# A change to a kernel

A Trainium2 kernel in raw Bass. Each change is traced through the code before it is run; then its result is given, and at the end why.

## The inputs

From the reference program:

~~~python
D_MODEL = 1024
BATCH = 1
SEQ = 1024
DEPTH = 1
DEC_BATCH = 8
DEC_SEQ = 4
PAST_LEN = 1024
PAGE_SIZE = 128
HEAD_DIM = 64
MIX_W = D_MODEL
ATT_W = MIX_W // 2
SB_HEADS = ATT_W // HEAD_DIM
SB_BIAS_INIT = -7.0
CONV_CH = MIX_W - ATT_W
CONV_WIDTH = 31
IN_W = 3 * ATT_W + 2 * CONV_CH
Q_BLOCK = 128
N_EXPERTS = 16
N_EXPERT_GROUPS = 4
EXPERTS_PER_GROUP = N_EXPERTS // N_EXPERT_GROUPS
TOP_K = 2
D_EXPERT = D_MODEL // 2
EPS = 1e-6
kernel_name = 'hymba_stickbreak_conformer_moe_step'
_drawn_inputs = setup_inputs
def setup_inputs(seed: int = 0) -> dict:
    key = jax.random.key(seed)
    ks = jax.random.split(key, 32)
    f32 = jnp.float32
    n_pages = PAST_LEN // PAGE_SIZE
    n_used = DEC_BATCH * n_pages
    n_pool = n_used + n_used // 4
    nrm = lambda k, shape, s: jax.random.normal(k, shape, f32) * s
    page_table = jax.random.permutation(ks[5], n_pool)[:n_used].reshape(DEC_BATCH, n_pages).astype(jnp.int32)
    return {
        'x_prompt': nrm(ks[0], (BATCH, SEQ, D_MODEL), 1.0),
        'x_sample': nrm(ks[1], (DEC_BATCH, DEC_SEQ, D_MODEL), 1.0),
        'cache_k': nrm(ks[2], (DEPTH, n_pool, PAGE_SIZE, SB_HEADS, HEAD_DIM), 1.0),
        'cache_v': nrm(ks[3], (DEPTH, n_pool, PAGE_SIZE, SB_HEADS, HEAD_DIM), 1.0),
        'state_conv': nrm(ks[4], (DEPTH, DEC_BATCH, CONV_WIDTH - 1, CONV_CH), 0.5),
        'page_table': page_table,
        'c_prompt': nrm(ks[6], (BATCH, D_MODEL), 1.0),
        'c_sample': nrm(ks[7], (DEC_BATCH, D_MODEL), 1.0),
        'w_ada': nrm(ks[8], (DEPTH, D_MODEL, 6 * D_MODEL), 0.5 * D_MODEL ** -0.5),
        'b_ada': nrm(ks[9], (DEPTH, 6 * D_MODEL), 0.02),
        'norm_mix': 1.0 + nrm(ks[10], (DEPTH, D_MODEL), 0.05),
        'norm_ffn': 1.0 + nrm(ks[11], (DEPTH, D_MODEL), 0.05),
        'w_in': nrm(ks[12], (DEPTH, D_MODEL, IN_W), D_MODEL ** -0.5),
        'q_norm': 1.0 + nrm(ks[13], (DEPTH, HEAD_DIM), 0.05),
        'k_norm': 1.0 + nrm(ks[14], (DEPTH, HEAD_DIM), 0.05),
        'sb_bias': SB_BIAS_INIT + nrm(ks[25], (DEPTH, SB_HEADS), 0.1),
        'conv_w': nrm(ks[15], (DEPTH, CONV_WIDTH, CONV_CH), CONV_WIDTH ** -0.5),
        'conv_b': nrm(ks[16], (DEPTH, CONV_CH), 0.02),
        'conv_ln_g': 1.0 + nrm(ks[17], (DEPTH, CONV_CH), 0.05),
        'conv_ln_b': nrm(ks[18], (DEPTH, CONV_CH), 0.02),
        'w_out': nrm(ks[19], (DEPTH, MIX_W, D_MODEL), MIX_W ** -0.5),
        'w_router': nrm(ks[20], (D_MODEL, N_EXPERTS), D_MODEL ** -0.5),
        'b_router': nrm(ks[21], (N_EXPERTS,), 0.01),
        'w_gate': nrm(ks[22], (DEPTH, N_EXPERTS, D_MODEL, D_EXPERT), D_MODEL ** -0.5),
        'w_up': nrm(ks[23], (DEPTH, N_EXPERTS, D_MODEL, D_EXPERT), D_MODEL ** -0.5),
        'w_down': nrm(ks[24], (DEPTH, N_EXPERTS, D_EXPERT, D_MODEL), D_EXPERT ** -0.5),
    }
def setup_inputs(seed=0):
    import zlib
    import numpy as np
    out = dict(_drawn_inputs(seed))
    spreads = {}
    factors = {'cache_k': 7.533,
     'cache_v': 5.912,
     'q_norm': 8.0,
     'sb_bias': 6.979,
     'conv_b': 5.156,
     'conv_ln_g': 4.128,
     'conv_ln_b': 8.0}
    for name, (base, spread) in spreads.items():
        noise = np.random.default_rng([zlib.crc32(name.encode()), seed]).standard_normal(out[name].shape)
        drawn = base * np.exp(spread * noise) if base else spread * noise
        out[name] = jnp.asarray(drawn.astype(out[name].dtype))
    for name, factor in factors.items():
        out[name] = (out[name] * factor).astype(out[name].dtype)
    return out
~~~

## The kernel

This version passes the check below. Parts that the changes do not touch are left out, as marked.

~~~python
from contextlib import ExitStack
import concourse.bass as bass
from concourse import mybir
F32 = mybir.dt.float32
BF16 = mybir.dt.bfloat16
I32 = mybir.dt.int32
ALU = mybir.AluOpType
ACT = mybir.ActivationFunctionType
AX_X = mybir.AxisListType.X
P = 128
EPS = 1e-6
NEG = -1.0e30
# ... lines 13 to 25 left out
def decoder_step(nc, x_prompt, x_sample, cache_k, cache_v, state_conv, page_table, c_prompt, c_sample,
# ... lines 27 to 33 left out
    NPOOL, PAGE, H, HD = cache_k.shape[1:]
    NPG = page_table.shape[1]
    PAST = NPG * PAGE
    AW = H * HD
# ... lines 38 to 42 left out
    KD = D // P
# ... lines 44 to 46 left out
    NPAIR = H // 2
    NCH = CC // P
    NCHUNK = w_in.shape[2] // 512
# ... lines 50 to 63 left out
    qT_d = nc.dram_tensor("qT_d", [NPAIR, P, SEQ], F32).ap()
    kT_d = nc.dram_tensor("kT_d", [NPAIR, P, SEQ], F32).ap()
# ... lines 66 to 79 left out
    with ctx:
# ... lines 81 to 90 left out
        identf = sb("identf", [P, P])
        identb = sb("identb", [P, P], BF16)
        causal = sb("causal", [P, P], BF16)
        before = sb("before", [P, P], BF16)
# ... lines 95 to 107 left out
        qTs = sb("qTs", [P, NPAIR, NS])
        kTs = sb("kTs", [P, NPAIR, NS])
# ... lines 110 to 151 left out
        bank = ctx.enter_context(nc.psum_tensor("bank", [P, 8, 512], F32))
# ... lines 153 to 201 left out
        O0 = 24576 - NPAIR * TOK
        oT = big[:, O0:].rearrange("p (c n) -> p c n", c=NPAIR)
# ... lines 204 to 214 left out
        q_bd = xt[:, 0, :].rearrange("p (b c n) -> p b c n", b=DB, c=NPAIR)
        strip_sum = sb("strip_sum", [P, P])
        own_rows = sb("own_rows", [P, NS])
        kT = mid[:, 0:NPAIR * PAST].rearrange("p (c n) -> p c n", c=NPAIR)
        k_pg = [v[:, n0 + g * AW:n0 + (g + 1) * AW]
                for v, n0 in ((big, 15368), (mid, NPAIR * PAST)) for g in range(NPG // 2)]
# ... lines 221 to 331 left out
        names = ("c_in const_in pool_const c_sig c_silu cT_ps cT_sb st_ps st_sb ada_used rows_done late_used "
# ... lines 333 to 336 left out
                 "kt_ps kt_act qbd_done s_mm s_keep s_sig eq_ready s_scan s_a s_at s_at_sb s_pv s_o_all s_o_ps s_o "
# ... lines 338 to 341 left out
        S = {n: sem(n) for n in names}
# ... lines 343 to 356 left out
        MM_ALL = NCHUNK * NTP + 2
# ... lines 358 to 367 left out
        k_in = ada_in
        turned = 3 * NPAIR * NTP
        early_pass = {"e_z": (S["qk_mm"], turned), "e_exp": (S["keep_done"], turned), "e_mask": (S["scan_done"], turned),
                      "e_rank": (S["a_done"], turned), "e_sel": (S["at_ps"], turned), "e_hot": (S["at_sb"], turned),
                      "e_hot32": (S["kt_act"], DB * NPG), "e_slots": (S["kt_ps"], 8 + DB * NPG), "e_col": (S["qbd_done"], 1),
# ... lines 373 to 381 left out
        K0 = 16
        w_in_in = [sem(f"w_in_in{i}") for i in range(NCHUNK)] + [S["w_attn_in"], S["w_conv_in"], S["x1_st"]]
# ... lines 384 to 398 left out
        def late_chunks(t, n):
            w, k = divmod(NCHUNK * (t - 1) + n, KD + 1)
# ... lines 401 to 410 left out
        def settle(eng):
            eng.sem_inc(settled, 1)
        def stage_pair(eng, pair):
            s = pair % 2
            eng.dma_start(stage[:, s, 0, :], qT_d[pair]).then_inc(stage_in[s], 16)
            eng.dma_start(stage[:, s, 1, :], kT_d[pair]).then_inc(stage_in[s], 16)
            eng.dma_start(stage[:, s, 2, :].rearrange("p (b n) -> p b n", b=NTP),
                          vp_out[:, pair * P:(pair + 1) * P].rearrange("(b p) n -> p b n", p=P))\
                .then_inc(stage_in[s], 16)
        block = ctx.enter_context(nc.Block())
        QB_ORDER = [qb for i in range(NTP // 2) for qb in (NTP - 1 - i, i)]
        U = NPAIR * NTP
        CYCLES = U // 2
        assert NTP == 8 and NPG == 8 and DB == 8 and CYCLES == 2 * DB and KS == 2 * PAGE
        def unit(u):
            return u // NTP, QB_ORDER[u % NTP]
        def keys(u):
            return (QB_ORDER[u % NTP] + 1) * P
        SUB = [(u, b0, min(b0 + 4, QB_ORDER[u % NTP] + 1)) for u in range(U)
               for b0 in range(QB_ORDER[u % NTP] // 4 * 4, -1, -4)]
        assert all([SUB[3 * c + i][0] for i in range(3)] == [2 * c, 2 * c, 2 * c + 1] for c in range(CYCLES))
        def subs_before(u):
            return sum(k < u for k, _, _ in SUB)
        PAGES = {c: (list(range(8)) if c == 0 else list(range(4 * (c + 1), 4 * (c + 2))) if c + 1 < CYCLES else [])
                 for c in range(CYCLES)}
        ROUND = []
        for c in range(CYCLES):
            if c >= 1:
                ROUND += [("a", 2 * (3 * c - 1) + h) for h in range(2)]
            ROUND += [("k", n) for n in PAGES[c][0:2]]
            ROUND += [("a", 2 * (3 * c) + h) for h in range(2)]
            ROUND += [("k", n) for n in PAGES[c][2:]]
            ROUND += [("a", 2 * (3 * c + 1) + h) for h in range(2)]
            if c == CYCLES - 2:
                ROUND += [("m", 0)]
        ROUND += [("a", 2 * (3 * CYCLES - 1) + h) for h in range(2)]
        TURN_BANK = {item: 4 + i % 2 for i, item in enumerate(ROUND)}
        @block.sync
        def _(sp):
            n_const = [0]
            def const(dst, src):
                n_const[0] += 16
                sp.dma_start(dst, src).then_inc(S["const_in"], 16)
            def load_bias(w):
                sp.dma_start(brow[:, w % 2, :], bass.AP(b_ada.tensor, w * D, [[AC, 4], [0, NS], [1, AC]]))\
                    .then_inc(brow_in[w % 2], 16)
            def load_early(hf, w, kh):
                g = 2 * w + kh
                if hf == 1:
                    sp.wait_ge(S["ada_used"], 4 * g + 4)
                c0 = w * D + 512 * hf
                sp.dma_start(ada[:, w, 4 * kh:4 * kh + 4, :],
                             w_ada[0, 512 * kh:512 * kh + 512, c0:c0 + 512].rearrange("(k p) n -> p k n", p=P))\
                    .then_inc(ada_in[4 * hf + g], 16)
            def load_late(n):
                w, k = 2 + n // KD, n % KD
                if n >= NLBUF:
                    sp.wait_ge(S["late_used"], n - NLBUF + 1)
                sp.dma_start(ada_late_sb[:, n % NLBUF, :], w_ada[0, k * P:(k + 1) * P, w * D:(w + 1) * D])\
                    .then_inc(late_in[n % NLBUF], 16)
            def load_w_in(k):
                sp.dma_start(w_in_sb[:, k, :], w_in[0, k * P:(k + 1) * P, :]).then_inc(w_in_in[k], 16)
            def load_first_x(t):
                sp.dma_start(xt[:, t % 2, :], xp[t * P:(t + 1) * P, :]).then_inc(x_in[t % 2], 16)
            load_early(0, 0, 0)
            sp.dma_start(c9[0:1, :], c_prompt).then_inc(S["c_in"], 16)
            sp.dma_start(c9[1:1 + DB, :], c_sample).then_inc(S["c_in"], 16)
            sp.dma_start(early_row[:, 0:2 * D], b_ada[0:1, 0:2 * D]).then_inc(S["mod1_in"], 16)
            sp.dma_start(early_row[:, 2 * D:3 * D], norm_mix[0:1, :]).then_inc(S["mod1_in"], 16)
            load_early(0, 0, 1)
            load_first_x(0)
            load_early(0, 1, 0)
            load_early(0, 1, 1)
            for k in range(KD // 2):
                load_w_in(k)
            for w in range(2):
                for kh in range(2):
                    load_early(1, w, kh)
            load_first_x(1)
            for k in range(KD // 2, KD):
                load_w_in(k)
            sp.wait_ge(S["h_ready"], 1)
            load_first_x(2)
            const(taps_in[0:CW, :], conv_w[0])
            const(taps_in[CW:CW + 1, :], conv_b)
            const(taps_in[CW + 1:CW + 2, :], conv_ln_g)
            const(taps_in[CW + 2:CW + 3, :], conv_ln_b)
            half_b = DB // 2
            for j in range(2):
                const(state_in[0:half_b * TAIL, j, :],
                      state_conv[0, j * half_b:(j + 1) * half_b].rearrange("b n c -> (b n) c"))
            const(bb[:, :], bass.AP(sb_bias.tensor, 0, [[0, P], [1, H]]))
            for j in range(4):
                const(bs[NS * j:NS * (j + 1), :], bass.AP(sb_bias.tensor, 0, [[1, H], [0, DS], [1, 1]]))
            const(pt[:, :], page_table.rearrange("b g -> (b g)").rearrange("(a n) -> a n", a=1))
            const(wr[:, :, :], w_router.rearrange("(k p) e -> p k e", p=P))
            const(br[:, :], bass.AP(b_router.tensor, 0, [[0, P], [1, E]]))
            const(qkw[:, 0, :], bass.AP(q_norm.tensor, 0, [[0, P], [1, HD]]))
            const(qkw[:, 1, :], bass.AP(k_norm.tensor, 0, [[0, P], [1, HD]]))
            assert n_const[0] == 16 * N_CONST
            sp.wait_ge(S["modT_ps"], 2)
            for n in range(NLBUF):
                load_late(n)
            def load_x(t):
                s = t % 2
                sp.wait_ge(S["h_ready"], t - 1)
                if t < NTP:
                    sp.dma_start(xt[:, s, :], xp[t * P:(t + 1) * P, :]).then_inc(x_in[s], 16)
                elif t == NTP:
                    sp.dma_start(xt[0:NS, s, :], xs).then_inc(x_in[s], 16)
            def store_kv(t):
                s = t % 2
                sp.wait_ge(S["qk_done"], t + 1)
                sp.dma_start(kp_out[t * P:(t + 1) * P, :], qk_t[:, s, AW:]).then_inc(kv_st[s], 16)
                sp.wait_ge(S["v_done"], t + 1)
                sp.dma_start(vp_out[t * P:(t + 1) * P, :], v_t[:, s, :]).then_inc(kv_st[s], 16)
                if t == NTP - 1:
                    sp.dma_start(new_conv_prompt[0, 0], glu_t[P - TAIL:P, s, :]).then_inc(kv_st[s], 16)
            def store_turned(t):
                sp.wait_ge(S["q_sb"], t + 1)
                sp.dma_start(qT_d.rearrange("c p n -> p c n")[:, :, t * P:(t + 1) * P],
                             qT_t.rearrange("p (c n) -> p c n", c=NPAIR)).then_inc(S["qkT_st"], 16)
                sp.wait_ge(S["k_sb"], t + 1)
                sp.dma_start(kT_d.rearrange("c p n -> p c n")[:, :, t * P:(t + 1) * P],
                             kT_t.rearrange("p (c n) -> p c n", c=NPAIR)).then_inc(S["qkT_st"], 16)
            def stage_first():
                n = SEQ - P
                sp.wait_ge(S["w_in_read"], N0["w_in_read"] + 1)
                sp.wait_ge(kv_st[0], 32 * (NTP // 2))
                sp.wait_ge(kv_st[1], 32 * (NTP // 2 - 1))
                sp.wait_ge(S["qkT_st"], 32 * (NTP - 1))
                sp.dma_start(stage[:, 0, 1, 0:n], kT_d[0, :, 0:n]).then_inc(stage_in[0], 16)
                sp.dma_start(stage[:, 0, 0, 0:n], qT_d[0, :, 0:n]).then_inc(stage_in[0], 16)
                sp.dma_start(stage[:, 0, 2, 0:n].rearrange("p (b n) -> p b n", b=NTP - 1),
                             vp_out[0:n, 0:P].rearrange("(b p) n -> p b n", p=P)).then_inc(stage_in[0], 16)
            def store_sample():
                s = NTP % 2
                sp.wait_ge(S["qk_done"], NT)
                sp.dma_start(ks_out.rearrange("b (j n) -> j b n", j=4), smp_qk[:, P:2 * P]).then_inc(kv_st[s], 16)
                sp.wait_ge(S["v_done"], NT)
                sp.dma_start(vs_out.rearrange("b (j n) -> j b n", j=4), smp_v).then_inc(kv_st[s], 16)
                for j in range(4):
                    sp.dma_start(bass.AP(new_conv_sample.tensor, (TAIL - DS) * CC + j * P,
                                         [[TAIL * CC, DB], [CC, DS], [1, P]]),
                                 smp_glu[NS * j:NS * (j + 1), :]).then_inc(S["conv_st"], 16)
            def store_mods(w):
                sp.wait_ge(S["late_rows"], w - 1)
                dst = mods_d[w - 2] if w < NADA - 1 else g2_d
                sp.dma_start(dst.rearrange("b (j n) -> j b n", j=4), mrow[:, w % 2, :])\
                    .then_inc(rows_stored[w % 2], 16)
            def pages_of(b):
                return [sp.value_load(pt[0:1, bass.ds(b * NPG + g, 1)], min_val=0, max_val=NPOOL - 1) for g in range(NPG)]
            def load_keys(b, pages):
                for g in range(NPG):
                    sp.wait_ge(S["kt_ps"], 8 * b + g + 1)
                    sp.dma_start(k_pg[g], ck[bass.ds(pages[g], 1), :, :].rearrange("a p n -> (a p) n"))\
                        .then_inc(k_in[g], 16)
            def load_values(b, pages):
# ... lines 569 to 574 left out
            for t in range(NT):
# ... lines 576 to 580 left out
                loads = [[m + NLBUF for m in late_chunks(t, n) if m + NLBUF < NLATE * KD] for n in range(NCHUNK)]
# ... lines 582 to 593 left out
                for n in range(1, NCHUNK):
# ... lines 595 to 634 left out
            for k in range(KD):
                sp.dma_start(w_out_sb[:, k, :], w_out[0, k * P:(k + 1) * P, :])\
                    .then_inc(S[("w_attn_in", "w_conv_in")[k // NPAIR]], 16)
# ... lines 638 to 741 left out
        def _(pool):
            c = Chain(pool, S["pool_c"])
            c.put(pool.memset(identf[:, :], 0.0))
# ... lines 745 to 755 left out
            for m in (identf, identb):
                ins = pool.affine_select(out=m[:, :], in_=m[:, :], compare_op=ALU.not_equal, fill=1.0, base=0,
                                         pattern=[[-1, P]], channel_multiplier=1)
                if m is identf:
# ... lines 760 to 776 left out
            for j in range(4):
                c.wait()
                own = strip_sum[:, 0:NS]
                c.put(pool.tensor_copy(own, identf[:, 0:NS]) if j == 0 else
                      pool.tensor_tensor(own, own, identf[:, NS * j:NS * (j + 1)], ALU.add))
# ... lines 782 to 784 left out
            for p in range(NPAIR):
                r0 = NS * p + 2 * DS * p
                c.put(pool.tensor_copy(own_rows[:, 2 * DS * p:2 * DS * (p + 1)], identf[:, r0:r0 + 2 * DS]))
# ... lines 788 to 945 left out
        def _(act):
# ... lines 947 to 967 left out
            def evac_hT(t, halves=(0, 1)):
# ... lines 969 to 971 left out
                if t >= 2:
                    act.wait_ge(S["mm_chunk"], NCHUNK * (t - 1))
# ... lines 974 to 1013 left out
            def evac_sample_qk():
                act.wait_ge(S["post_ps"], 3 * NT)
                for j, (dst, done) in enumerate(((qTs, "q_sb"), (kTs, "k_sb"))):
                    nc.scalar.activation(dst[:, :, :], bank[:, 5 + j, 0:P].rearrange("p (k n) -> p k n", k=NPAIR),
# ... lines 1018 to 1025 left out
            for t in range(NTP):
# ... lines 1027 to 1029 left out
                act.wait_ge(S["mm_chunk"], NCHUNK * t + 2)
# ... lines 1031 to 1039 left out
                act.wait_ge(S["mm_chunk"], NCHUNK * t + 4)
# ... lines 1041 to 1045 left out
                act.wait_ge(S["mm_chunk"], NCHUNK * t + 5)
# ... lines 1047 to 1093 left out
            def evac_aT(i):
# ... lines 1095 to 1097 left out
                for h in range(2):
                    act.wait_ge(S["at_ps"], 2 * i + h + 1)
                    nc.scalar.activation(aT[u % 2][h][:, b0 * P:b1 * P], bank[:, TURN_BANK["a", 2 * i + h], 0:(b1 - b0) * P],
                                         ACT.Copy).then_inc(S["at_sb"], 1)
            def evac_page(n):
# ... lines 1103 to 1105 left out
                act.wait_ge(S["kt_ps"], 8 + n + 1)
                act.wait_ge(S["s_mm"], n // NPG)
                g = n % NPG
                nc.scalar.activation(kT[:, :, g * P:(g + 1) * P],
                                     bank[:, TURN_BANK["k", n], :].rearrange("p (c n) -> p c n", c=NPAIR),
# ... lines 1111 to 1135 left out
            for c in range(CYCLES):
# ... lines 1137 to 1152 left out
                for n in PAGES[c][0:2]:
# ... lines 1154 to 1156 left out
                for n in PAGES[c][2:]:
# ... lines 1158 to 1300 left out
        def _(pe):
            pe.wait_ge(S["pool_const"], 1)
            pe.wait_ge(S["c_silu"], 1)
            for k in range(KD):
                mm = pe.transpose(bank[:, 0, k * 16:k * 16 + 1 + DB], c9[:, k * P:(k + 1) * P],
                                  identf[0:1 + DB, 0:1 + DB])
# ... lines 1307 to 1322 left out
            def turn_rows(hf):
                pe.wait_ge(S["rows_done"], hf + 1)
                if hf == 1:
                    pe.wait_ge(S["modT_sb"], 1)
                for w in range(2):
                    mm = pe.transpose(bank[:, 7, w * P:(w + 1) * P], mrow[:, w, hf * P:(hf + 1) * P], identf[:, :])
                mm.then_inc(S["modT_ps"], 1)
# ... lines 1330 to 1337 left out
                        mm = pe.matmul(bank[NS * j:NS * (j + 1), 5 * hf, w * P:(w + 1) * P], cT[:, k, :],
                                       ada[:, w, k, j * P:(j + 1) * P], start=False, stop=(k == KD - 1))
                    mm.then_inc(S["ada_used"], 1)
            def ada_late(n):
                w, k = 2 + n // KD, n % KD
                if k == 0:
                    pe.wait_ge(S["late_rows" if w >= 3 else "v_done"], w - 2 if w >= 3 else 1)
                pe.wait_ge(late_in[n % NLBUF], 16 * (n // NLBUF) + 16)
                ada_block(2, ada_late_sb[:, n % NLBUF, :], k).then_inc(S["late_used"], 1)
            def turn_h(t):
                pe.wait_ge(S["h_ready"], t + 1)
                if t >= 1:
                    pe.wait_ge(S["hT_sb"], 2 * t)
                if t >= 2:
                    pe.wait_ge(S["q_sb"], t - 1)
                    pe.wait_ge(S["k_sb"], t - 1)
                for k in range(KD):
                    mm = pe.transpose(bank[:, 5 + k // 4, (k % 4) * P:(k % 4 + 1) * P],
                                      hrow[:, t % 2, k * P:(k + 1) * P], identf[:, :])
                mm.then_inc(S["hT_ps"], 1)
            def turn_post(t):
                s = t % 2
                pe.wait_ge(S["glu_done"], t + 1)
                if t >= 1:
                    pe.wait_ge(S["glu_sb"], t)
                if t < 2:
                    pe.wait_ge(S["st_sb"], 1 + 2 * NCH * t)
                for ch in range(NCH if t < NTP else 1):
                    gated = glu_t[:, s, ch * P:(ch + 1) * P] if t < NTP else smp_glu
                    mm = pe.transpose(bank[:, 7, ch * P:(ch + 1) * P], gated, identf[:, :])
                mm.then_inc(S["post_ps"], 1)
                if t == NTP:
                    return
                pe.wait_ge(S["qk_done"], t + 1)
                pe.wait_ge(S["hT_sb"], min(2 * (t + 2), 2 * NT))
                for j in range(2):
                    for p in range(NPAIR):
                        mm = pe.transpose(bank[:, 5 + j, p * P:(p + 1) * P],
                                          qk_t[:, s, j * AW + p * P:j * AW + (p + 1) * P], identf[:, :])
                    mm.then_inc(S["post_ps"], 1)
            def turn_sample_qk():
                pe.wait_ge(S["qk_done"], NT)
                pe.wait_ge(S["q_sb"], NTP)
                pe.wait_ge(S["k_sb"], NTP)
                for j in range(2):
                    pe.transpose(bank[:, 5 + j, 0:P], smp_qk[:, j * P:(j + 1) * P], identf[:, :])\
                        .then_inc(S["post_ps"], 1)
            pe.wait_ge(S["cT_sb"], 1)
            ada_early(0, 0)
            def sample_chunk(w0, w1, out_bank, k0, k1):
                s = NTP % 2
                w_of = w_in_sb.rearrange("p k (w j n) -> p k w j n", w=NCHUNK, j=4)
                for k in range(k0, k1):
                    for j in range(4):
                        mm = pe.matmul(bank[NS * j:NS * (j + 1), out_bank, 0:(w1 - w0) * P],
                                       hT[:, s, k, 0:NS], w_of[:, k, w0:w1, j, :],
                                       start=(k == 0), stop=(k == KD - 1))
                return mm
            def turn_taps():
                pe.wait_ge(S["const_in"], 16 * N_CONST)
                pe.wait_ge(S["modT_sb"], 2)
                for ch in range(NCH):
                    mm = pe.transpose(bank[:, 7, ch * 64:ch * 64 + CW + 3], taps_in[0:CW + 3, ch * P:(ch + 1) * P],
                                      identf[0:CW + 3, 0:CW + 3])
                mm.then_inc(S["st_ps"], 1)
            def turn_state(j):
                if j == 0:
                    pe.wait_ge(S["glu_sb"], 1)
                else:
                    pe.wait_ge(S["st_sb"], 1 + NCH)
                for ch in range(NCH):
                    mm = pe.transpose(bank[:, 7, ch * 120:(ch + 1) * 120],
                                      state_in[0:120, j, ch * P:(ch + 1) * P], identf[0:120, 0:120])
                mm.then_inc(S["st_ps"], 1)
            turn_h(0)
            ada_early(0, 1)
            turn_rows(0)
            pe.wait_ge(S["pool_const"], 2)
            for k in range(KD):
                if k == KD // 2:
                    turn_rows(1)
                if k % 4 == 3:
                    pe.wait_ge(S["hT_sb"], k // 4 + 1)
                else:
                    pe.wait_ge(S["hT_first"], 3 * (k // 4) + k % 4 + 1)
                pe.wait_ge(w_in_in[k], 16)
                for n, cc in enumerate(CHUNKS):
                    if k == KD // 2 - 1 and n == 1:
                        ada_early(1, 0)
                        ada_early(1, 1)
                    mm = pe.matmul(bank[:, cc, :], hT[:, 0, k, :], w_in_sb[:, k, cc * 512:(cc + 1) * 512],
                                   start=(k == 0), stop=(k == KD - 1))
                    if k == KD - 1:
                        mm.then_inc(S["mm_chunk"], 1)
                if k == KD - 2:
                    turn_h(1)
            for t in range(1, NTP):
                s = t % 2
                pe.wait_ge(S["hT_sb"], 2 * t + 2)
                for n, (cc, freed) in enumerate(zip(CHUNKS, ("glu_done", "glu_done", "qk_scaled", "qk_scaled",
                                                             "v_done"))):
                    pe.wait_ge(S[freed], t)
                    if cc < 2:
                        pe.wait_ge(S["qk_sq"], t)
                    if cc == 4:
                        pe.wait_ge(S["sg_done"], t)
                        pe.wait_ge(S["v_done"], t)
                    if cc == 2:
                        pe.wait_ge(S["sg_done"], t + 1)
                    for k in range(KD):
                        mm = pe.matmul(bank[:, 4 if cc == 2 else cc, :], hT[:, s, k, :], w_in_sb[:, k, cc * 512:(cc + 1) * 512],
                                       start=(k == 0), stop=(k == KD - 1))
                    mm.then_inc(S["mm_chunk"], 1)
                    if t == 1 and n == 0:
                        turn_taps()
                    if n == 1:
                        turn_post(t - 1)
                    if n == 2:
                        turn_h(t + 1)
                    if t == 1 and n >= 3:
                        turn_state(n - 3)
                    for m in late_chunks(t, n):
                        ada_late(m)
            pe.wait_ge(S["hT_sb"], 2 * NT)
            pe.wait_ge(S["glu_done"], NTP)
            sample_chunk(3, 5, 3, 0, 2)
            pe.wait_ge(S["v_done"], NTP)
            sample_chunk(0, 3, 4, 0, 2).then_inc(S["w_in_read"], 1)
            sample_chunk(3, 5, 3, 2, KD).then_inc(S["mm_chunk"], 1)
            turn_post(NTP - 1)
            sample_chunk(0, 3, 4, 2, KD).then_inc(S["mm_chunk"], 1)
            turn_post(NTP)
            def scores(i):
                u, b0, b1 = SUB[i]
                pair, qb = unit(u)
                s, n = pair % 2, (b1 - b0) * P
                if u % NTP == 0 and b1 > qb:
                    pe.wait_ge(stage_in[s], 48 * (pair // 2 + 1))
                if u == 0:
                    pe.wait_ge(S["own_staged"], N0["own_staged"] + 3)
                if i >= 2:
                    pe.wait_ge(S["sig_done"], 2 * (i - 1))
                own = b1 > qb
                for h in range(2):
                    mm = pe.matmul(bank[:, 2 * (i % 2) + h, 0:n], stage[64 * h:64 * h + 64, s, 0, qb * P:(qb + 1) * P],
                                   stage[64 * h:64 * h + 64, s, 1, b0 * P:b1 * P], start=True, stop=not own)
                    if not own:
                        mm.then_inc(S["qk_mm"], 1)
                if own:
                    for h in range(2):
                        pe.matmul(bank[:, 2 * (i % 2) + h, n - P:n], identb[:, :], causal[:, :],
                                  start=False, stop=True).then_inc(S["qk_mm"], 1)
            def turn_bank_free(item):
                at = ROUND.index(item)
                if at >= 2:
                    kind, n = ROUND[at - 2]
                    if kind == "a":
                        pe.wait_ge(S["at_sb"], n + 1)
                    elif kind == "k":
                        pe.wait_ge(S["kt_act"], n + 1)
                    else:
                        pe.wait_ge(S["ln_cent"], N0["ln_cent"] + 1)
                else:
                    pe.wait_ge(S["q_sb"], NT)
            def turn_a(i):
                u, b0, b1 = SUB[i]
                for h in range(2):
                    pe.wait_ge(S["a_done"], 2 * i + h + 1)
                    turn_bank_free(("a", 2 * i + h))
                    for kb in range(b0, b1):
                        mm = pe.transpose(bank[:, TURN_BANK["a", 2 * i + h], (kb - b0) * P:(kb - b0 + 1) * P],
                                          sig[u % 2][h][:, kb * P:(kb + 1) * P], identf[:, :])
                    mm.then_inc(S["at_ps"], 1)
            def values(u):
                pair, qb = unit(u)
                s = pair % 2
                pe.wait_ge(S["at_sb"], 2 * subs_before(u + 1))
                if u >= 1:
                    pe.wait_ge(S["o_sb"], u)
                for kb in range(qb + 1):
                    for h in range(2):
                        mm = pe.matmul(bank[64 * h:64 * h + 64, 6, 0:P],
                                       stage[:, s, 2, kb * P + 64 * h:kb * P + 64 * h + 64],
                                       aT[u % 2][h][:, kb * P:(kb + 1) * P], start=(kb == 0), stop=(kb == qb))
                mm.then_inc(S["pv_mm"], 1)
            def turn_page(n):
                b, g = n // NPG, n % NPG
                pe.wait_ge(k_in[g], K0 + 16 * (b + 1))
                turn_bank_free(("k", n))
                for p in range(NPAIR):
                    mm = pe.transpose(bank[:, TURN_BANK["k", n], p * P:(p + 1) * P], k_pg[g][:, p * P:(p + 1) * P],
                                      identf[:, :])
                mm.then_inc(S["kt_ps"], 1)
            def scores_s(b):
                pe.wait_ge(S["kt_act"], NPG * (b + 1))
                if b == 0:
                    pe.wait_ge(S["qbd_done"], 1)
                    pe.wait_ge(S["glu_sb"], NT)
                else:
                    pe.wait_ge(S["s_o"], 2 * b)
                for p in range(NPAIR):
                    for j in range(4):
                        pe.matmul(bank[NS * j:NS * (j + 1), 7, 0:KS], q_bd[:, b, p, :], kT[:, p, j * KS:(j + 1) * KS],
                                  start=(p == 0), stop=(p == NPAIR - 1))
                for p in range(NPAIR):
                    pe.matmul(bank[3 * NS:, 7, KS:KS + DS], q_bd[:, b, p, :], kTs[:, p, b * DS:(b + 1) * DS],
                              start=(p == 0), stop=False)
                pe.matmul(bank[3 * NS:, 7, KS:KS + DS], q_of_row[:, :, :].rearrange("p h i -> p (h i)"),
                          causal[0:DS, 0:DS], start=False, stop=True).then_inc(S["s_mm"], 1)
            def turn_a_s(b):
                pe.wait_ge(S["s_a"], b + 1)
                for i in range(2):
                    pe.transpose(bank[:, 7, i * P:(i + 1) * P], sig_s[:, i * P:(i + 1) * P], identf[:, :])
                pe.transpose(bank[0:DS, 7, 2 * P:3 * P], sig_s[:, KS:KS + DS], identf[:, :]).then_inc(S["s_at"], 1)
            def values_s(b):
                pe.wait_ge(S["v_in"], 16 * (NPG + 1) * (b + 1))
                pe.wait_ge(S["s_at_sb"], 2 * (b + 1))
                for g in range(NPG):
                    i, j = g % 2, g // 2
                    for p in range(NPAIR):
                        pe.matmul(bank[NS * p:NS * (p + 1), 7, 0:P], aT_s[:, i * P + NS * j:i * P + NS * (j + 1)],
                                  v_pg[:, g, p * P:(p + 1) * P], start=(g == 0), stop=False)
                for p in range(NPAIR):
                    mm = pe.matmul(bank[NS * p:NS * (p + 1), 7, 0:P], aT_s[0:DS, 2 * P + 3 * NS:3 * P],
                                   v_new[:, p * P:(p + 1) * P], start=False, stop=True)
                mm.then_inc(S["s_pv"], 1)
            def strips_to_o(b):
                pe.wait_ge(S["s_o_all"], b + 1)
                pe.matmul(bank[:, 7, 0:NS], o_all, own_rows[:, :], start=True, stop=True).then_inc(S["s_o_ps"], 1)
            def ln_mean(j, out_bank):
                n = LN_COLS[j][1]
                pe.wait_ge(S["ln_sum"], N0["ln_sum"] + LN_SUMMED[j])
                if j >= 1:
                    pe.wait_ge(S["ln_norm"], N0["ln_norm"] + j)
                pe.matmul(bank[:, out_bank, 0:n], mean_of[:, :], ln_s[j][:, 0:n], start=True, stop=True)\
                    .then_inc(S["ln_mean"], 1)
            pe.wait_ge(S["qk_scaled"], NTP)
            pe.wait_ge(S["qk_sq"], NTP)
            scores(0)
            pe.wait_ge(S["qk_var"], NT)
            pe.wait_ge(S["late_rows"], NADA - 2)
            pe.wait_ge(S["mm_chunk"], MM_ALL)
            pe.sem_inc(S["kt_ps"], 8)
            pe.sem_inc(S["s_pv"], 1)
            for c in range(CYCLES):
                u, b = 2 * c, c // 2
                scores(3 * c + 1)
                if c >= 1:
                    turn_a(3 * c - 1)
                    values(u - 2)
                scores(3 * c + 2)
                if c == 0:
                    turn_sample_qk()
                    pe.wait_ge(S["v_done"], NT)
                if c % 2 == 1:
                    turn_a_s(b)
                elif c >= 2:
                    strips_to_o(b - 1)
                for n in PAGES[c][0:2]:
                    turn_page(n)
                if c + 1 < CYCLES:
                    scores(3 * c + 3)
                turn_a(3 * c)
                if c >= 1:
                    values(u - 1)
                for n in PAGES[c][2:]:
                    turn_page(n)
                turn_a(3 * c + 1)
                if c % 2 == 0:
                    scores_s(b)
                else:
                    values_s(b)
                if c == CYCLES - 2:
                    turn_bank_free(("m", 0))
                    ln_mean(0, TURN_BANK["m", 0])
            turn_a(3 * CYCLES - 1)
            values(U - 2)
            strips_to_o(DB - 1)
            values(U - 1)
            MIX_AT = {t: max(u for u in range(U) if unit(u)[1] == t) + 1 for t in range(NTP)}
            def mix(t, part, halves=(0, 1), ks=(0, NPAIR)):
                if part == 0:
                    pe.wait_ge(S["o_sb"], MIX_AT[t])
                    if t >= 2:
                        pe.wait_ge(S["x1_tmp"], N0["x1_tmp"] + t - 1)
                    if t == 0:
                        pe.wait_ge(S["sig_done"], 2 * len(SUB))
                        pe.wait_ge(S["w_attn_in"], 16 + 16 * NPAIR)
                else:
                    pe.wait_ge(S["ln_done"], N0["ln_done"] + t // 4 + 1)
                    if t == 0:
                        pe.wait_ge(S["w_conv_in"], 16 + 16 * NPAIR)
                cat = oT if part == 0 else cvT
                for cc in halves:
                    for k in range(part * NPAIR + ks[0], part * NPAIR + ks[1]):
                        mm = pe.matmul(bank[:, 2 * (t % 2) + cc, :], cat[:, k % NPAIR, t * P:(t + 1) * P],
                                       w_out_sb[:, k, cc * 512:(cc + 1) * 512], start=(k == 0), stop=(k == KD - 1))
                if part == 1 and halves[-1] == 1:
                    mm.then_inc(S["mix_mm"], 1)
            def mix_sample():
                pe.wait_ge(S["x1_tmp"], N0["x1_tmp"] + NTP - 1)
                pe.wait_ge(S["s_o"], 2 * DB)
                pe.wait_ge(S["ln_done"], N0["ln_done"] + 3)
                for k in range(KD):
                    cat = oT if k < NPAIR else cvT
                    for j in range(4):
                        mm = pe.matmul(bank[NS * j:NS * (j + 1), 0, 0:AC], cat[:, k % NPAIR, SEQ:TOK],
                                       w_out_sb[:, k, AC * j:AC * (j + 1)], start=(k == 0), stop=(k == KD - 1))
                mm.then_inc(S["mix_mm"], 1)
            def row_sum():
                pe.wait_ge(S["x2_sq"], N0["x2_sq"] + NT)
                pe.wait_ge(S["e_xsb"], N0["e_xsb"] + 2)
                pe.matmul(bank[:, 1, 0:1], strip_sum[:, :], st[:, 5:6], start=True, stop=True).then_inc(S["row_sum"], 1)
            def ln_var(j):
                pe.wait_ge(S["ln_sum2"], N0["ln_sum2"] + j + 1)
                if j == 0:
                    pe.wait_ge(S["s_o"], 2 * DB)
                for i, (c0, n) in enumerate(LN_BLOCKS[j]):
                    mm = pe.matmul(bank[0:n, 7, i:i + 1], ln_s[j][:, c0:c0 + n], mean_of[:, 0:1], start=True, stop=True)
                mm.then_inc(S["ln_var"], 1)
            def ln_spread(j):
                n = LN_BLOCKS[j][0][1]
                pe.wait_ge(S["ln_diag"], N0["ln_diag"] + LN_DIAGS[j])
                pe.matmul(bank[:, 7, 0:LN_COLS[j][1]], mean_of[0:n, :], ln_d[0:n, 0:LN_COLS[j][1]], start=True, stop=True)\
                    .then_inc(S["ln_bc"], 1)
            def route(t):
                pe.wait_ge(S["h2_done"], N0["h2_done"] + t + 1)
                if t >= 1:
                    pe.wait_ge(S["h2T_sb"], 2 * t)
                for k in range(KD if t < NTP else 2):
                    mm = pe.transpose(bank[:, 4 + k // 4, (k % 4) * P:(k % 4 + 1) * P], h2[t % 2][:, k * P:(k + 1) * P],
                                      identf[:, :])
                mm.then_inc(S["h2_ps"], 1)
            def router_strips(t):
                pe.wait_ge(S["h2T_sb"], 2 * t + 2)
                for i in range(KD // 4):
                    for j in range(4):
                        k = KD // 4 * j + i
                        n, turned = (P, h2T[:, t % 2, k, :]) if t < NTP else \
                            (NS, h2T[:, t % 2, k % 2, NS * (k // 2):NS * (k // 2 + 1)])
                        mm = pe.matmul(lg_strip[NS * j:NS * j + E, t % 2, 0:n], wr[:, k, :], turned,
                                       start=(i == 0), stop=(i == KD // 4 - 1))
                mm.then_inc(S["lgT_ps"], 1)
            def router_sum(t):
                n = P if t < NTP else NS
# ... lines 1683 to 1705 left out
            def early_turn(s):
                pe.wait_ge(xg_in[s], EARLY)
                pe.wait_ge(S["x1_tmp"], N0["x1_tmp"] + (NTP - 1, NTP)[s])
                for k in range(KD):
                    mm = pe.transpose(bank[:, XE_BANKS[s][k // 4], (k % 4) * P:(k % 4 + 1) * P],
                                      xe[:, s, k * P:(k + 1) * P], identf[:, :])
# ... lines 1712 to 1724 left out
            def early_turn_act(s):
                pe.wait_ge(S["e_act"], N0["e_act"] + NEB + s + 1)
                for k in range(KF):
                    mm = pe.transpose(bank[:, EA_BANK[s], k * P:(k + 1) * P], acte[:, s, k * P:(k + 1) * P], identf[:, :])
# ... lines 1729 to 1801 left out
            def to_slots(out, rows, cols, split):
                for a in range(2 * NT):
                    n = cols(a).shape[-1]
                    for half, c0, c1 in ((slice(0, UR), 0, split), (slice(UR, P), split, n)):
                        mm = pe.matmul(out[half, :, 0:c1 - c0], rows[:, a, :], cols(a)[:, :, c0:c1],
# ... lines 1807 to 1820 left out
            def turn_x(s, banks):
                for k in range(KD):
                    mm = pe.transpose(bank[:, banks[k // 4], (k % 4) * P:(k % 4 + 1) * P],
                                      xg[:, s, k * P:(k + 1) * P], identf[:, :])
                mm.then_inc(S["xg_ps"], 1)
            def gate_or_up(s, w, k0, k1, held=None):
                w_sb = (wg_sb, wu_sb)[w]
                held = held or (w_sb[:, 0, :, :], w_sb[:, 1, :, :])
                for k in range(k0, k1):
                    for x in range(2):
                        half = slice(UR * x, UR * (x + 1))
# ... lines 1832 to 1834 left out
            def turn_act(s):
                for k in range(KF):
                    mm = pe.transpose(bank[:, 4, k * P:(k + 1) * P], act_t[:, s, k * P:(k + 1) * P], identf[:, :])
                mm.then_inc(S["aT_ps"], 1)
            def down(s, w):
                for k in range(KF):
                    for x in range(2):
                        half = slice(UR * x, UR * (x + 1))
# ... lines 1843 to 1900 left out
            def last_up(hf, k0, k1):
                f = slice(F // 2 * hf, F // 2 * (hf + 1))
                for k in range(k0, k1):
                    for x in range(2):
                        half = slice(UR * x, UR * (x + 1))
# ... lines 1906 to 1909 left out
            def last_turn(hf):
                for k in (2 * hf, 2 * hf + 1):
                    mm = pe.transpose(bank[:, 4 + hf, k * P:(k + 1) * P], act_t[:, 1, k * P:(k + 1) * P], identf[:, :])
                mm.then_inc(S["aT_ps"], 1)
            def last_down(hf, w):
                for k in (2 * hf, 2 * hf + 1):
                    for x in range(2):
                        half = slice(UR * x, UR * (x + 1))
# ... lines 1918 to 1939 left out
        def _(dve):
# ... lines 1941 to 1952 left out
            def sample_hT():
                t = NT - 1
                dve.wait_ge(S["hT_ps"], t + 1)
                dve.wait_ge(S["mm_chunk"], NCHUNK * (t - 1))
# ... lines 1957 to 1972 left out
            def early_rows(hf):
                half = slice(P * hf, P * hf + P)
# ... lines 1975 to 2009 left out
            for t in range(NTP):
                s = t % 2
                dve.wait_ge(S["sg_done"], t + 1)
                dve.wait_ge(S["mm_chunk"], NCHUNK * t + 2)
# ... lines 2014 to 2078 left out
            def spread_sample_q():
# ... lines 2080 to 2082 left out
                for h in range(H):
                    pp = slice(64 * (h % 2), 64 * (h % 2) + 64)
# ... lines 2085 to 2108 left out
            def stick_s(b):
# ... lines 2110 to 2113 left out
                strip = [slice(NS * j, NS * (j + 1)) for j in range(4)]
# ... lines 2115 to 2127 left out
            def evac_o_s(b):
                dve.wait_ge(S["s_o_ps"], b + 1)
                own = bank[:, 7, 0:NPAIR * 2 * DS].rearrange("p (c n) -> p c n", c=NPAIR)
                for hh in range(2):
                    pp = slice(64 * hh, 64 * hh + 64)
# ... lines 2133 to 2156 left out
            for cy in range(CYCLES):
# ... lines 2158 to 2176 left out
                if cy == CYCLES - 2:
                    ln_center(0, TURN_BANK["m", 0])
# ... lines 2179 to 2193 left out
            def ln_diag(j):
                dve.wait_ge(S["ln_std"], N0["ln_std"] + j + 1)
                for i, (c0, n) in enumerate(LN_BLOCKS[j]):
                    V.tensor_scalar(ln_d[0:n, c0:c0 + n], identf[0:n, 0:n], st[0:n, 20 + i:21 + i], float(CC),
# ... lines 2198 to 2390 left out
            def early_combine(s):
# ... lines 2392 to 2394 left out
                for h in range(2):
                    half = slice(512 * h, 512 * (h + 1))
# ... lines 2397 to 2601 left out
            for half, n in ((slice(0, UR), MT), (slice(UR, P), MB)):
                c.put(V.tensor_copy(r_tok[half, 0:n], bank[half, 2, 0:n]))
            for half, n in ((slice(0, UR), MT), (slice(UR, P), MB)):
# ... lines 2605 to 2642 left out
            def combine(t, d, nth):
                dve.wait_ge(S["y_mm"], 2 * t + 6)
                dve.wait_ge(grow_in[d], 16 * nth)
                for h in range(2):
                    half = slice(512 * h, 512 * (h + 1))
# ... lines 2648 to 2672 left out
            for hf in range(2):
                dve.wait_ge(S["u_mm"], last + 1 + hf)
                settle(dve)
                f = slice(F // 2 * hf, F // 2 * (hf + 1))
# ... lines 2677 to 2681 left out
            for h in range(2):
                half = slice(512 * h, 512 * (h + 1))
# ... lines 2684 to 2715 left out
~~~

## The check

Each version is built for the chip and then run in the instruction-level simulator with its race detector on. The run must end, and the outputs must be finite and agree with the reference within bounds. A version can fail by a data race, a semaphore race, a deadlock, NaN or inf, wrong values, a read of memory that it has not written, or a refusal by the build. The simulator fills memory that was never written with NaN and refuses most reads of bytes that still belong to an earlier tile.

## Change 1, to the kernel above

~~~diff
--- before.py
+++ after.py
@@ -1520,14 +1520,18 @@
                                        stage[:, s, 2, kb * P + 64 * h:kb * P + 64 * h + 64],
                                        aT[u % 2][h][:, kb * P:(kb + 1) * P], start=(kb == 0), stop=(kb == qb))
                 mm.then_inc(S["pv_mm"], 1)
-            def turn_page(n):
+            def turn_pages(n):
                 b, g = n // NPG, n % NPG
-                pe.wait_ge(k_in[g], K0 + 16 * (b + 1))
-                turn_bank_free(("k", n))
-                for p in range(NPAIR):
-                    mm = pe.transpose(bank[:, TURN_BANK["k", n], p * P:(p + 1) * P], k_pg[g][:, p * P:(p + 1) * P],
-                                      identf[:, :])
-                mm.then_inc(S["kt_ps"], 1)
+                for j in range(2):
+                    pe.wait_ge(k_in[g + j], K0 + 16 * (b + 1))
+                    turn_bank_free(("k", n + j))
+                for crossed in range(2):
+                    for p in range(NPAIR):
+                        for r in range(2):
+                            j, rows = (r + crossed) % 2, slice(64 * r, 64 * (r + 1))
+                            mm = pe.transpose(bank[:, TURN_BANK["k", n + j], p * P + 64 * r:p * P + 64 * (r + 1)],
+                                              k_pg[g + j][rows, p * P:(p + 1) * P], identf[rows, rows])
+                mm.then_inc(S["kt_ps"], 2)
             def scores_s(b):
                 pe.wait_ge(S["kt_act"], NPG * (b + 1))
                 if b == 0:
@@ -1593,15 +1597,15 @@
                     turn_a_s(b)
                 elif c >= 2:
                     strips_to_o(b - 1)
-                for n in PAGES[c][0:2]:
-                    turn_page(n)
+                for n in PAGES[c][0:2:2]:
+                    turn_pages(n)
                 if c + 1 < CYCLES:
                     scores(3 * c + 3)
                 turn_a(3 * c)
                 if c >= 1:
                     values(u - 1)
-                for n in PAGES[c][2:]:
-                    turn_page(n)
+                for n in PAGES[c][2::2]:
+                    turn_pages(n)
                 turn_a(3 * c + 1)
                 if c % 2 == 0:
                     scores_s(b)
~~~

### Trace

1. The diff, in order.
- Hunk 1: `turn_page(n)` becomes `turn_pages(n)`, covering pages n and n+1. It touches `k_in[g]` and `k_in[g + 1]`, banks `TURN_BANK["k", n]` and `TURN_BANK["k", n + 1]`, `k_pg[g + j]`, `identf[rows, rows]` and `kt_ps`, now incremented once by 2. Each 128-row transpose becomes two 64-row transposes.
- Hunk 2: `PAGES[c][0:2]` is stepped by 2, before `scores(3 * c + 3)`.
- Hunk 3: `PAGES[c][2:]` is stepped by 2, after `turn_a(3 * c)` and `values(u - 1)`.

2. Page pairing. For c=0, `PAGES` is 0..7: the first loop gives n=0, the second 2, 4, 6. For c=1 it is 8..11: n=8, then 10. For c=14 it is 60..63: n=60, then 62. For c=15 it is empty. Every n is even, so g is 0, 2, 4 or 6, g+1 is at most 7, and both pages share batch b. The lists have even length, so no page is dropped or doubled.

3. Can waiting for both pages up front deadlock? In `ROUND`, c=0 gives k0, k1, a0, a1, k2..k7, a2, a3. k0 and k1 have `at` 0 and 1 and wait `q_sb >= NT`. k2 waits `at_sb` 1 and k3 waits `at_sb` 2; both come from `turn_a(0)`, which the PE has issued. k4 waits `kt_act` 3 and k5 waits 4, which need pages 2 and 3, completed by the earlier pair. At c=1, k8 follows a4, a5 from `turn_a(2)`, issued before it. No wait points at an item of the same pair, because the distance in `ROUND` is 2 and the pair is adjacent.

4. Does loading close a cycle? `load_keys` waits `kt_ps >= 8 * b + g + 1`. With the preliminary `sem_inc(S["kt_ps"], 8)`, batch 1 g=1 waits for 10, reached when pair (0,1) finishes. Batch 1's pair (8,9) therefore waits on loads whose `kt_ps` waits depend only on batch 0's turns, all before it on the PE queue. The sync queue's interleaving with `load_values` is partly left out, but no new dependence on a later page arises from the printed waits.

5. Semaphore totals. After pair n the count is 8 + n + 2. `evac_page(n)` waits 8 + n + 1 and is met by 10 for n=0, and 10 serves n=1 exactly. The last pair, n=62, ends at 72, the same as before. The single increment is on the last transpose: crossed=1, p=3, r=1, so j=0. The Trainium skill's TensorE page says MATMULs start and complete in issue order, so it also covers bank n+1. An increment of 2 on an engine instruction differs from the skill's usual 1; the printed lines show no rule at the builder for it, so this remains a small risk.

6. Values and operands. For r=1, input is `k_pg[g + j][64:128, p*128:p*128+128]`, shape [64,128]. The identity block `identf[64:128, 64:128]` is a true 64×64 identity, since `affine_select` fills the full diagonal. The output is [128,64] at columns p*128+64..p*128+127, which are exactly the transposed rows 64..127. With r=0, columns p*128..p*128+63. Over crossed 0 and 1, each (j, r) occurs once: crossed=0 gives (0,0),(1,1); crossed=1 gives (1,0),(0,1). Four values of p fill all 512 columns of both banks. Start partitions 0 and 64 are matching operand bases, as `scores` already uses with `stage[64 * h:64 * h + 64, ...]`. Nothing is left unwritten, and these transposes overwrite rather than accumulate, so clearing of written-bits by neighbours costs nothing.

7. Which array tiles write which banks? Input rows 0..63 occupy the upper half of the array's rows, input rows 64..127 the lower half: two row tiles. Each output spans all 128 partitions, so all four quadrants of its bank. The Trainium skill's PSUM page says different row tiles may not access one bank at the same time, that software must order them, and that two such writes in one bank × quadrant raise a collision. Does the crossing keep them apart?

8. For c=0, n=0 the banks are 4 (j=0) and 5 (j=1). The stream on the PE is:
- crossed=0: p0 r0→4, p0 r1→5, p1 r0→4, p1 r1→5, ..., p3 r0→4, p3 r1→5.
- crossed=1: p0 r0→5, p0 r1→4, ..., p3 r0→5, p3 r1→4.
Within either pass the upper tile writes one bank and the lower tile the other, so neighbours never share a bank.

9. The seam. The last instruction of crossed=0 is rows 64..127 into bank 5, columns 448..511. The next instruction is rows 0..63 into bank 5, columns 0..63. They are adjacent, in different row tiles, in one bank and the same quadrants. Does anything order them? The loop body contains only `pe.transpose`; both bank waits and `k_in` waits sit before `for crossed`. No semaphore is raised until the end. The TensorE page states that matmuls in different row groups run concurrently with starts about 4 ns apart, and in-order completion does not prevent their overlap. Disjoint columns do not help, as collisions go by bank × quadrant.

10. A second seam pair: p3 r0→4 of crossed=0, and p0 r1→4 of crossed=1, are three issue places apart, also with no wait. The seam repeats for each of the 32 pairs. By contrast, the old transposes used all 128 rows, so consecutive ones shared the row groups; `scores` gives each h its own bank, and its later identity matmul uses all rows. The printed old path lacks this pattern.

11. Neighbouring accesses. After a pair, `scores` or `turn_a` follows; `turn_a` entries wait through `turn_bank_free` for `kt_act`, so their banks have been evacuated. ACT reads a bank only after the final increment, so PE against ACT stays ordered.

12. Weighing. Waits, values and shapes hold. The seam between the two `crossed` passes leaves two row tiles writing one PSUM bank with no order, on the first pair already. The forecast is a bank conflict reported as a race; the remaining doubt is whether the detector follows row tiles on one engine's queue.

Verdict before the run: it fails with a data race (chance of passing: 27 in 100).

### Result

The version failed with a data race.

~~~text
PsumBankConflict: PSUM bank conflict (core 0): PE WRITE(bank) and the earlier PE WRITE(bank) both use PSUM bank 5, partitions 0-31, and nothing orders them: the earlier instruction is PE instruction #877 and engine PE is only synchronized with PE instructions through #869. PSUM collision: two Tensor Engine matmuls from different row tiles (stationary operands at SBUF partitions 64 and 0, tiling mode 64x128) write the same PSUM bank quadrant (partitions 0-127 and 0-127) without ordering. The PE array runs different row tiles of one tiling mode concurrently; on trn2 this is NRT error 1004 (PSUM_COLLISION) at 4 or more fp32 columns per matmul and silently wrong sums at 1-2 columns.
Prior Instruction I-4792 :  PE Matmult out=[dt.float32@bank_set+3008:[[4096, 128], [1, 64]]] in=[dt.float32@identf_set+8256:[[128, 64], [1, 64]], dt.float32@big_set+1589128:[[24576, 64], [1, 128]]] start_tensor_calc=True stop_tensor_calc=True is_transpose=True tile_size=(64, 128) tile_position=(64, 0) 
Current Instruction I-4793 :  PE Matmult out=[dt.float32@bank_set+2560:[[4096, 128], [1, 64]]] in=[dt.float32@identf_set:[[128, 64], [1, 64]], dt.float32@big_set+15880:[[24576, 64], [1, 128]]] start_tensor_calc=True stop_tensor_calc=True is_transpose=True tile_size=(64, 128) tile_position=(0, 0) 
~~~

## Trying a fix

Step 9 found it: #877 is the tile from partition 64, I-4793 the tile from partition 0, both in bank 5; PE is synchronized only through #869. The repair needs a completion wait between passes. `kt_ps` can carry it if `evac_page` and `load_keys` wait for the whole pair.

~~~diff
--- before.py
+++ after.py
@@ -563,5 +563,5 @@
             def load_keys(b, pages):
                 for g in range(NPG):
-                    sp.wait_ge(S["kt_ps"], 8 * b + g + 1)
+                    sp.wait_ge(S["kt_ps"], 8 * b + g // 2 * 2 + 2)
                     sp.dma_start(k_pg[g], ck[bass.ds(pages[g], 1), :, :].rearrange("a p n -> (a p) n"))\
                         .then_inc(k_in[g], 16)
@@ -1104,5 +1104,5 @@
                     act.wait_ge(kv_st[0], 32 * (NTP // 2))
                     act.wait_ge(kv_st[1], 32 * (NTP // 2) + 16)
-                act.wait_ge(S["kt_ps"], 8 + n + 1)
+                act.wait_ge(S["kt_ps"], 8 + n // 2 * 2 + 2)
                 act.wait_ge(S["s_mm"], n // NPG)
                 g = n % NPG
@@ -1527,4 +1527,6 @@
                     turn_bank_free(("k", n + j))
                 for crossed in range(2):
+                    if crossed == 1:
+                        pe.wait_ge(S["kt_ps"], 8 + n + 1)
                     for p in range(NPAIR):
                         for r in range(2):
@@ -1532,5 +1534,5 @@
                             mm = pe.transpose(bank[:, TURN_BANK["k", n + j], p * P + 64 * r:p * P + 64 * (r + 1)],
                                               k_pg[g + j][rows, p * P:(p + 1) * P], identf[rows, rows])
-                mm.then_inc(S["kt_ps"], 2)
+                    mm.then_inc(S["kt_ps"], 1)
             def scores_s(b):
                 pe.wait_ge(S["kt_act"], NPG * (b + 1))
~~~

The first pass ends with `kt_ps` at 8 + n + 1, and PE waits for that before the crossed pass, so both seam pairs are ordered. Evacuation and reloads wait for the even count at the pair's end; the final total stays 72, and all later increments follow on PE. The remaining risk is an unprinted waiter on an odd count, which would now pass halfway through a pair, or a fault hidden behind the first. Chance of passing: 87 in 100.

The patched version passed the check.

The run confirms that the wait between the passes orders both banks' seams, and that the raised thresholds neither deadlock nor race. The patch cures the fault and keeps the 64-row pieces; a chip did not run it. It gives up any overlap of the two passes and the single increment per pair. The changed waits in `evac_page` and `load_keys` were not tested alone. The passing run found no harm from an unprinted waiter on `kt_ps`.

## Why change 1 failed

The deciding rule is in the Trainium skill's PSUM page: different row tiles may not access one bank at the same time, and software must order them. Disjoint columns do not lift it. Before the change each page transpose read all 128 rows with the whole `identf[:, :]`, so there was one full-height row tile and no second one to collide with.

On a chip (not run), 64 fp32 columns exceed the 4 at which the page measured error 1004, so harm is expected.

The trace in hindsight. Steps 9 and 10 decided it, and both hold. Step 9 placed the seam that the result reports. Step 10's bank 4 pair is a second instance by the same rule; the wait between the passes in the patched version orders it too.

Step 11 slips in saying that `scores` or `turn_a` follows a pair: at c=0, pairs (2,3) and (4,5) are each followed directly by another pair, whose `turn_bank_free` waits on `kt_act` keep the banks ordered all the same. Step 1 counts three hunks where the diff prints two; its hunks 2 and 3 are both in the second.

The result settles the doubt in step 12: the detector does follow row tiles within the PE queue. On step 5's doubt about an increment of 2: the build accepted it, and the patched version increments `kt_ps` by 1 per pass. Step 4 leaned on the left-out `load_values` interleaving; the patched version, whose key loads also wait for whole pairs, ran to the end.

To carry over. When full-height TensorE transposes or matmuls are split into row tiles that alternate banks, list the issue order across the turn of every loop as well as inside it, and look for two row tiles writing one PSUM bank quadrant with no wait between them. If a wait is added on a shared counter, raise the thresholds of the other waiters that its halfway value would release.
